# A change to a kernel

A Trainium2 kernel in raw Bass. Each change is traced through the code before it is run; then its result is given, and at the end why.

## The inputs

From the reference program:

~~~python
D_MODEL = 1024
BATCH = 1
SEQ = 1024
DEPTH = 2
N_META = 16
HEAD_DIM = 64
N_Q_HEADS = 16
N_KV_HEADS = 4
Q_PER_KV = N_Q_HEADS // N_KV_HEADS
D_ATTN = N_Q_HEADS * HEAD_DIM
D_KV = N_KV_HEADS * HEAD_DIM
WINDOW = 128
BLOCK = 128
ROPE_THETA = 10000.0
ATTN_SCALE = HEAD_DIM ** -0.5
NEG_INF = -1e30
D_SSM = D_MODEL // 2
SSM_GROUP = 16
N_SSM_GROUPS = D_SSM // SSM_GROUP
SSM_STATE = 64
DT_MIN = 1e-3
DT_MAX = 1e-1
D_FF = 4 * D_MODEL
RMS_EPS = 1e-6
D_IN = D_SSM + D_ATTN + 2 * D_KV + 2 * D_MODEL
kernel_name = "hybrid_s5_swa_sink_gated_block"
_drawn_inputs = setup_inputs
def setup_inputs(seed: int = 0) -> dict:
    key = jax.random.key(seed)
    ks = jax.random.split(key, 24)
    f32 = jnp.float32
    def nrm(k, shape, std):
        return std * jax.random.normal(k, shape, f32)
    G, N, C = N_SSM_GROUPS, SSM_STATE, SSM_GROUP
    a_im_init = math.pi * jnp.arange(N, dtype=f32)[None, None, :]
    return {
        "x": nrm(ks[0], (BATCH, SEQ, D_MODEL), 1.0),
        "meta_tokens": nrm(ks[1], (N_META, D_MODEL), 1.0),
        "norm_mix_pre": 1.0 + nrm(ks[2], (DEPTH, D_MODEL), 0.02),
        "norm_mix_post": 1.0 + nrm(ks[3], (DEPTH, D_MODEL), 0.02),
        "norm_mlp_pre": 1.0 + nrm(ks[4], (DEPTH, D_MODEL), 0.02),
        "norm_mlp_post": 1.0 + nrm(ks[5], (DEPTH, D_MODEL), 0.02),
        "w_in": nrm(ks[6], (DEPTH, D_MODEL, D_IN), D_MODEL ** -0.5),
        "ssm_a_re": -0.5 + nrm(ks[7], (DEPTH, G, N), 0.01),
        "ssm_a_im": a_im_init + nrm(ks[8], (DEPTH, G, N), 0.01),
        "ssm_log_dt": jax.random.uniform(ks[9], (DEPTH, G), f32, math.log(DT_MIN), math.log(DT_MAX)),
        "ssm_b_re": nrm(ks[10], (DEPTH, G, N, C), (2.0 * C) ** -0.5),
        "ssm_b_im": nrm(ks[11], (DEPTH, G, N, C), (2.0 * C) ** -0.5),
        "ssm_c_re": nrm(ks[12], (DEPTH, G, C, N), 0.5),
        "ssm_c_im": nrm(ks[13], (DEPTH, G, C, N), 0.5),
        "ssm_d": nrm(ks[14], (DEPTH, G, C), 1.0),
        "w_glu": nrm(ks[15], (DEPTH, D_SSM, D_SSM), D_SSM ** -0.5),
        "b_glu": nrm(ks[16], (DEPTH, D_SSM), 0.01),
        "attn_sinks": nrm(ks[17], (DEPTH, N_Q_HEADS), 0.5),
        "w_o_ssm": nrm(ks[18], (DEPTH, D_SSM, D_MODEL), D_SSM ** -0.5),
        "w_o_attn": nrm(ks[19], (DEPTH, D_ATTN, D_MODEL), D_ATTN ** -0.5),
        "w_out": nrm(ks[20], (DEPTH, D_MODEL, D_MODEL), D_MODEL ** -0.5),
        "w_up": nrm(ks[21], (DEPTH, D_MODEL, D_FF), D_MODEL ** -0.5),
        "w_down": nrm(ks[22], (DEPTH, D_FF, D_MODEL), D_FF ** -0.5),
    }
def setup_inputs(seed=0):
    import zlib
    import numpy as np
    out = dict(_drawn_inputs(seed))
    spreads = {}
    factors = {'norm_mix_post': 3.07,
     'norm_mlp_pre': 8.975,
     'norm_mlp_post': 9.74,
     'ssm_a_re': 64.0,
     'b_glu': 8.0,
     'attn_sinks': 8.0}
    for name, (base, spread) in spreads.items():
        noise = np.random.default_rng([zlib.crc32(name.encode()), seed]).standard_normal(out[name].shape)
        drawn = base * np.exp(spread * noise) if base else spread * noise
        out[name] = __import__('jax').numpy.asarray(drawn.astype(out[name].dtype))
    for name, factor in factors.items():
        out[name] = (out[name] * factor).astype(out[name].dtype)
    return out
~~~

## The kernel

This version passes the check below. Parts that the changes do not touch are left out, as marked.

~~~python
from contextlib import ExitStack
import numpy as np
import concourse.bass as bass
from concourse import mybir
P = 128
D = 1024
SEQ = 1024
NMETA = 16
DEPTH = 2
KD = D // P
L = SEQ + NMETA
NC3 = 3
CW = 348
LP = NC3 * CW
NBLK = SEQ // P
NH = 16
NKV = 4
HD = 64
G_S = 32
CG = 16
NS = 64
# ... lines 22 to 29 stand in the diff
SCALE = HD ** -0.5
KEYS = 288
KOFF = 144
NEG = -1e30
S_U, S_Q, S_K, S_V, S_G = 0, 4, 12, 14, 16
S_OA, S_GLU, S_OS, S_OUT, S_FF = 32, 40, 44, 52, 60
STRIPS = 124
A_PER, B_PER = 74, 54
A_INIT, B_INIT = 4, 4
# ... lines 39 to 43 left out
ds = bass.ds
# ... lines 45 to 60 left out
def build(nc, x, meta, norms, w_in, a_re, a_im, log_dt, b_re, b_im, c_re, c_im, d_skip, w_glu, b_glu, sinks,
          w_o_ssm, w_o_attn, w_out, w_up, w_down, cos_t, sin_t, mask_t, mask0_t, ident_t, out):
    with ExitStack() as ctx:
# ... lines 64 to 87 left out
        PW = at("pw", [P, CT + 1, NP, 2], M1 + 2752)
        PWs = at("pw_s", [P, CT + 1, NP, 2], M1 + 3040)
# ... lines 90 to 93 left out
        BB = at("b_bar", [P, 4, 2, CG], M1 + 4288)
        T1p = at("pool_t1", [P, P], M1 + 4416)
        T2p = at("pool_t2", [P, P], M1 + 4544)
# ... lines 97 to 105 left out
        Uch = at("u_chunk", [P, 8, NCH], R1)
        St = at("s5_state", [P, 4, 2, NCH + 1], R1 + 1040)
        MinT = at("m_in_t", [P, 4, 2, CT * CG], R1 + 2088)
        Min = at("m_in", [P, 4, 2, P], R1 + 3112)
        Mtoe = at("m_toe", [P, 8, P], R1 + 4136)
        W9 = at("w9", [P, 4, 2, (CT + 1) * CG], R1 + 5160)
        dsk = at("d_skip", [P, 8], R1 + 6312)
        Gs = at("g_small", [P, 8, P], R1 + 2088)
# ... lines 114 to 124 left out
        Bx = at("b_raw", [P, 4, 2, CG], R2 + 8096)
        Cc = at("c_conj", [P, 4, 2, CG], R2 + 8224)
        gst = at("gate_stage", [P, LP], R1 + 6320)
        Craw = at("c_raw", [P, 2, P], R1 + 7364)
# ... lines 129 to 131 left out
        PB = ctx.enter_context(nc.psum_tensor("ps_b", [P, 3, 512], F32))
        PC = ctx.enter_context(nc.psum_tensor("ps_c", [P, 2, 512], F32))
        PS = [PB[:, 0, :], PB[:, 1, :]]
        PT = [PB[:, 2, :], PC[:, 0, :]]
        PO = PC[:, 1, :]
        BK4 = [PB[:, 0, :], PB[:, 1, :], PB[:, 2, :], PC[:, 0, :]]
# ... lines 138 to 141 left out
        ud = dram("u_spill", (512, CT, NCH))
        yd = dram("y_spill", (512, CT, NCH))
        def sem(name):
            return ctx.enter_context(nc.semaphore(name))
# ... lines 146 to 166 left out
        x_stored = sem("x_stored")
        tab_loaded = sem("tab_loaded")
        u_copied = sem("u_copied")
        u_stored = [sem("u_stored0"), sem("u_stored1")]
        rot_ready = sem("rot_ready")
        rope_done = sem("rope_done")
# ... lines 173 to 176 left out
        stt_done = sem("stt_done")
# ... lines 178 to 180 left out
        tr_done = sem("tr_done")
        pt_act = sem("pt_act")
        pt_dve = sem("pt_dve")
        pv_done = sem("pv_done")
        y_out = sem("y_out")
        m0_done = [sem(f"meta_{k}") for k in ("scores", "max", "exp", "p", "tr", "pt", "pv", "y")]
# ... lines 187 to 189 left out
        b_loaded = sem("b_loaded")
        s5_min = sem("s5_min")
        s5_w = sem("s5_w")
# ... lines 193 to 198 stand in the diff
        s5_scan = sem("s5_scan")
        y_stored = sem("y_stored")
        yr_loaded = sem("yr_loaded")
# ... lines 202 to 215 left out
        passed = sem("passed")
# ... lines 217 to 219 left out
        block = ctx.enter_context(nc.Block())
        W = dict(
            w_in=w_in.rearrange("l r c -> (l r) c"), w_oa=w_o_attn.rearrange("l r c -> (l r) c"),
# ... lines 223 to 228 stand in the diff
            return PA if a_use(s) is not None else PB
        @block.sync
        def _(sp):
            sp.dma_start(ident[:, :], ident_t).then_inc(const_loaded, 16)
            sp.dma_start(XT[0:NMETA, 0, :], meta).then_inc(xtok_loaded, 16)
            for n in range(NBLK):
                sp.dma_start(XT[:, n + 1, :], x[n * P:(n + 1) * P, :]).then_inc(xtok_loaded, 16)
            for l in range(DEPTH):
                for i in range(4):
                    sp.dma_start(gains[:, l, i, :], norms[i][l].rearrange("(k p) -> p k", p=P), allow_slow_non_contiguous=True).then_inc(const_loaded, 16)
                sp.dma_start(bglu[:, l, :], b_glu[l].rearrange("(k p) -> p k", p=P), allow_slow_non_contiguous=True).then_inc(const_loaded, 16)
                sp.dma_start(sink[:, l, :], sinks[l].partition_broadcast(P)).then_inc(const_loaded, 16)
            sp.dma_start(mask0[0:NMETA, :], mask0_t).then_inc(const_loaded, 16)
            sp.wait_ge(w_split, 1)
            sp.dma_start(WRAW[:, 0, :, :], W["w_in"][0:D, 0:P].rearrange("(k p) c -> p k c", p=P)).then_inc(w_loaded[0], 16)
            with sp.Fori(0, DEPTH) as l:
                S = l * STRIPS
                def strip(s, par, rows, row0, col0, ks):
                    sp.wait_ge(w_split, s + 1)
                    sp.sem_inc(passed, 1)
                    sp.dma_start(WRAW[:, par, 0:ks, :],
                                 rows[ds(row0, ks * P), ds(col0, P)].rearrange("(k p) c -> p k c", p=P)
                                 ).then_inc(w_loaded[par], 16)
                def tables():
                    sp.wait_ge(h_ready, l * 16 + 8)
                    sp.dma_start(cosb[:, :], cos_t).then_inc(tab_loaded, 16)
                    sp.dma_start(sinb[:, :], sin_t).then_inc(tab_loaded, 16)
                    sp.dma_start(mask_cur[:, :], mask_t[0]).then_inc(tab_loaded, 16)
# ... lines 257 to 265 stand in the diff
                with sp.Fori(0, 2) as i:
                    for par in range(2):
                        strip(S + S_GLU + 2 * i + par, par, W["w_glu"], l * 512, (2 * i + par) * P, 4)
                with sp.Fori(0, 4) as i:
                    for par in range(2):
                        strip(S + S_OS + 2 * i + par, par, W["w_os"], l * 512, (2 * i + par) * P, 4)
                with sp.Fori(0, 4) as i:
# ... lines 273 to 285 left out
        def _(pe):
            pe.sem_inc(strip_done, 2)
            pe.sem_inc(sq_used, 2)
            pe.sem_inc(tr_done, 1)
            pe.wait_ge(const_loaded, 16 * 14)
            pe.wait_ge(xtok_loaded, 16 * (NBLK + 1))
# ... lines 292 to 298 left out
            with pe.Fori(0, DEPTH) as l:
                S, A, B = l * STRIPS, l * A_PER + A_INIT, l * B_PER + B_INIT
# ... lines 301 to 349 left out
                pe.sem_inc(passed, 1)
                for h in range(NH):
                    kv, hb = h // 4, HD * (h % 2)
# ... lines 353 to 356 left out
                pe.sem_inc(passed, 1)
# ... lines 358 to 363 left out
                pe.sem_inc(passed, 1)
                ptm = pt_sb[:, 0, 0:2, :].rearrange("p a b -> p (a b)").rearrange("p (v j g q) -> p v g j q", v=4, j=2, g=2)
                for kv in range(NKV):
                    for g in range(2):
                        mm = pe.matmul(PO[HD * g:HD * g + HD, kv * 32:kv * 32 + 32], vmeta[0:NMETA, kv * HD:(kv + 1) * HD],
                                       ptm[0:NMETA, kv, g, :, :], start=True, stop=True)
                mm.then_inc(m0_done[6], 1)
# ... lines 371 to 395 stand in the diff
                        for j in range(2):
# ... lines 397 to 418 stand in the diff
                            mm = pe.matmul(PT[g % 2][0:CG, p * P:(p + 1) * P], BB[gb:gb + NS, p, ri, :],
# ... lines 420 to 429 stand in the diff
                                mm = pe.matmul(BK4[p][NS * g2:NS * g2 + NS, ri * NCH:(ri + 1) * NCH],
# ... lines 431 to 441 stand in the diff
                        pe.matmul(o, Mtoe[:, g, :], Uch[:, g, :], start=True, stop=False)
# ... lines 443 to 458 stand in the diff
                            pe.wait_ge(free_a, A + 9 + gi + 4 * i + 1)
# ... lines 460 to 478 stand in the diff
                zl = BL[:, 4:8, :]
                strips(S_GLU, 4, 4, BL, zl, waits=lambda k: pe.wait_ge(z_ready, l * 4 + k + 1))
                strips(S_OS, 8, 4, XR, XR[:, 4:8, :], waits=lambda k: pe.wait_ge(z2_ready, l * 4 + k + 1))
# ... lines 482 to 491 left out
            A, B = DEPTH * A_PER + A_INIT, DEPTH * B_PER + B_INIT
            pe.wait_ge(x_ready, 16 * DEPTH + 1)
            for n in range(NBLK):
                ps, fr, u0 = (PA, free_a, A) if n % 2 == 0 else (PB, free_b, B)
                pe.wait_ge(fr, u0 + n // 2 + 1)
                for k in range(KD):
                    mm = pe.transpose(ps[:, k // 4, (k % 4) * P:(k % 4 + 1) * P],
                                      X[:, k, NMETA + n * P:NMETA + (n + 1) * P], ident[:, :])
# ... lines 500 to 506 stand in the diff
            def w_high(s, par):
                s2 = s[1]
                act.wait_ge(w_loaded[par], 16 * (s2 + 1))
                act.wait_ge(strip_done, s[0] + 1)
                act.activation(WHI[:, par, :, :], WRAW[:, par, :, :], ACT.Copy).then_inc(w_hi, 1)
            w_high((0, 0), 0)
            act.wait_ge(const_loaded, 16 * 14)
            act.activation(bgluh[:, :, :], bglu[:, :, :], ACT.Copy, scale=0.5)
            act.wait_ge(pool_init, 1)
            for k in range(KD):
# ... lines 517 to 519 left out
                act.activation(X[:, k, 0:NMETA], ps[:, 2, 0:NMETA], ACT.Copy).then_inc(fr, 1)
                act.wait_ge(fr, k // 2 + 2)
                act.drain()
                act.dma_start(xd[k], X[:, k, :]).then_inc(x_stored, 16)
            with act.Fori(0, DEPTH) as l:
                S, S2 = l * STRIPS, l * (STRIPS // 2)
                A, B = l * A_PER + A_INIT, l * B_PER + B_INIT
# ... lines 527 to 583 left out
                for par in range(2):
                    nxt(S_V + par, 0)
                    act.wait_ge(strip_done, S + S_V + par + 3)
# ... lines 587 to 592 left out
                act.wait_ge(rope_done, l * 10 + 11)
# ... lines 594 to 598 left out
                def stage(n):
                    act.activation(qst[:, :, :], QY[:, :, ds(NMETA + n * P, P)], ACT.Copy)
                    for sh in range(2):
                        for dh in range(2):
                            mm = act.activation(kst[HD * dh:HD * dh + HD, sh::2, 32:KEYS],
                                                kbuf[HD * sh:HD * sh + HD, :, ds(NMETA + n * P, 2 * P)], ACT.Copy)
                    mm.then_inc(stage_qk, 1)
# ... lines 606 to 608 left out
                act.activation(stat[0:NMETA, 5, :], stat[0:NMETA, 4, :], ACT.Exp).then_inc(m0_done[2], 1)
                act.wait_ge(m0_done[4], l + 1)
# ... lines 611 to 623 stand in the diff
                                           accum_out=stat[:, 3, g:g + 1])
                        act.activation(stat[:, 5, 0:4], stat[:, 4, 0:4], ACT.Exp).then_inc(exp_done, 1)
                        gi = u8 // 2
                        if u8 % 2 == 0:
                            w_high((S + S_G + gi + 4 * i + 1, S2 + S_G // 2 + (gi + 1) // 2 + 2 * i), (gi + 1) % 2)
                        else:
                            act.wait_ge(strip_done, S + S_G + gi + 4 * i + 3)
                            act.wait_ge(g_stored, 16 * (l * 16 + 4 * i + gi) + 16)
# ... lines 632 to 640 stand in the diff
                        act.wait_ge(tr_done, un + 2)
                        act.activation(pt_sb[:, 0, :, :], PT[0].rearrange("p (a b) -> p a b", a=4), ACT.Copy)
# ... lines 643 to 682 stand in the diff
                with act.Fori(0, KD) as k:
                    act.activation(HH[:, ds(k, 1), :], QY[:, ds(k, 1), :], ACT.Copy).then_inc(ys_hi, 1)
                act.wait_ge(yr_loaded, 64 * (l + 1))
                for k in range(4):
                    act.wait_ge(ge[1], l * 4 + k + 1)
                    act.activation(MT[:, 2, 0:L].rearrange("p (j t) -> p j t", t=CT),
                                   X[:, k, 0:L].rearrange("p (t j) -> p j t", t=CT), ACT.Square).then_inc(ge[0], 1)
                    act.wait_ge(ge[2], l * 4 + k + 1)
                    act.activation(MT[:, 3, 0:L], MT[:, 2, 0:L], ACT.Tanh, scale=0.7978845608028654).then_inc(ge[3], 1)
                    act.wait_ge(ev_f, l * EVF + k + 1)
                    act.activation(BL[:, k, :], X[:, 4 + k, :], ACT.Copy, scale=0.5).then_inc(ev_hi, 1)
# ... lines 694 to 696 left out
                with act.Fori(0, 2) as i:
                    for par in range(2):
                        nxt(S_GLU + par, i)
                        act.wait_ge(strip_done, S + S_GLU + par + 2 * i + 3)
# ... lines 701 to 704 left out
                        act.activation(XR[:, ds(2 * i + par, 1), :], MT[:, 3:4, :], ACT.Copy, scale=0.25).then_inc(ev_hi, 1)
# ... lines 706 to 776 left out
        def _(dve):
# ... lines 778 to 795 left out
            with dve.Fori(0, DEPTH) as l:
                S = l * STRIPS
                A, B = l * A_PER + A_INIT, l * B_PER + B_INIT
# ... lines 799 to 878 left out
                dve.tensor_tensor(pflat, pflat, st0[1].unsqueeze(2).to_broadcast([NMETA, NH, NMETA]), ALU.mult).then_inc(m0_done[3], 1)
                dve.wait_ge(m0_done[6], l + 1)
                dve.tensor_copy(QY[:, :, 0:NMETA], PO[:, 0:P].rearrange("p (t q) -> p t q", t=KD)).then_inc(m0_done[7], 1)
                def y_store(un, kv, n):
# ... lines 883 to 891 stand in the diff
                        for g in range(4):
                            dve.wait_ge(scores_done, 4 * un + g + 1)
                            dve.scalar_tensor_tensor(out=s_sb[:, g, :], in0=PS[g % 2][:, 0:KEYS], scalar=SCALE,
                                                     in1=mask[:, :], op0=ALU.mult, op1=ALU.add).then_inc(stt_done, 1)
# ... lines 896 to 898 left out
                        sk = sink[:, ds(l, 1), 4 * kv:4 * kv + 4].rearrange("p a b -> p (a b)")
# ... lines 900 to 905 left out
                        dve.wait_ge(exp_done, un + 1)
# ... lines 907 to 909 left out
                        dve.drain()
                        for g in range(4):
# ... lines 912 to 926 stand in the diff
                dve.wait_ge(yr_loaded, 64 * (l + 1))
                for k in range(4):
                    yr = X[:, k, 0:L].rearrange("p (t j) -> p j t", t=CT)
                    tk = lambda t: t.rearrange("p (j t) -> p j t", t=CT)
# ... lines 931 to 940 left out
                with dve.Fori(0, 4) as i:
                    for par in range(2):
                        w_low(S + S_OA + par + 1 + 2 * i, (par + 1) % 2)
                        t = 2 * i + par
                        dve.wait_ge(strip_done, S + S_OA + t + 3)
# ... lines 946 to 979 left out
                with dve.Fori(0, 4) as q:
# ... lines 981 to 987 left out
                    dve.sem_inc(passed, 1)
                    with dve.Fori(0, 4) as i:
                        for par in range(2):
                            t = 2 * i + par
                            w_low(S + S_FF + 8 + par + 1 + 2 * i + 16 * q, (par + 1) % 2)
                            dve.wait_ge(strip_done, S + S_FF + 8 + t + 16 * q + 3)
# ... lines 994 to 997 left out
        def _(pool):
            def await_(s, v):
                pool.wait_ge(s, v)
                pool.sem_inc(passed, 1)
            pool.sem_inc(mix_acc, 1)
            pool.sem_inc(y_stored, 128)
            pool.memset(ones[:, :], 1.0)
# ... lines 1005 to 1015 stand in the diff
                tt(t1, x, re_b, ALU.mult)
                tt(t2, x, im_b, ALU.mult)
                pool.drain()
                return tt(o, t1, t2[:, :, ::-1] if len(t2.shape) == 3 else t2[:, :, ::-1, :], op)
            with pool.Fori(0, DEPTH) as l:
                await_(h_ready, l * 16 + 8)
                await_(x_stored, 16 * (KD + 16 * l))
# ... lines 1023 to 1030 left out
                for t, v in ((are, a_pn[0]), (aim, a_pn[1])):
                    pool.dma_start(t, v[ds(l, 1), :, :].rearrange("o q p -> (o q) p"), allow_slow_non_contiguous=True).then_inc(s5_coef, 16)
                for g2 in range(2):
                    pool.dma_start(ldt[NS * g2:NS * g2 + NS, :], dt_v[ds(l, 1), g2, :].to_broadcast([NS, NP]), allow_slow_non_contiguous=True).then_inc(s5_coef, 16)
                await_(s5_coef, 64 * (l + 1))
# ... lines 1036 to 1120 left out
                await_(rope_done, l * 10 + 11)
                for k in range(2):
                    await_(u_stored[k], 16 * (2 * l + 2) + 16)
# ... lines 1124 to 1173 stand in the diff
                    def step(dst, src, k, n):
                        a1 = T1p[:, 0:8 * n].rearrange("p (a i c) -> p a i c", a=4, i=2)
                        a2 = T2p[:, 0:8 * n].rearrange("p (a i c) -> p a i c", a=4, i=2)
                        tab, tabs = P8[:, k, pr, :].rearrange("p o a i -> p (o a) i"), P8s[:, k, pr, :].rearrange("p o a i -> p (o a) i")
                        tt(a1, src, rb(tab, n), ALU.mult)
                        tt(a2, src, ib(tabs, n), ALU.mult)
                        pool.drain()
                        tt(a1, a1, a2[:, :, ::-1, :], ALU.subtract)
# ... lines 1182 to 1195 stand in the diff
                    pool.dma_start(X[:, k, 0:L], yd[k * P:(k + 1) * P, :, :].rearrange("c t j -> c (t j)")).then_inc(yr_loaded, 16)
                await_(g_stored, 16 * 16 * (l + 1) + 16)
                def gate(t, par):
                    pool.dma_start(MT[:, par:par + 1, :], gd[ds(t, 1), :, :].rearrange("o p w -> p o w")).then_inc(gate_loaded[par], 16)
                A, B = l * A_PER + A_INIT, l * B_PER + B_INIT
                for par in range(2):
                    gate(8 + par, par)
                with pool.Fori(1, 4) as i:
                    for par in range(2):
                        await_(free_a if par == 0 else free_b,
                                     (A + a_use(S_OA) if par == 0 else B + b_use(S_OA + 1)) + i + 1)
                        gate(8 + 2 * i + par, par)
                for par in range(2):
                    await_(free_a if par == 0 else free_b,
                                 (A + a_use(S_OA) if par == 0 else B + b_use(S_OA + 1)) + 4 + 1)
                    gate(par, par)
                with pool.Fori(1, 4) as i:
                    for par in range(2):
                        await_(free_a if par == 0 else free_b,
                                     (A + a_use(S_OS) if par == 0 else B + b_use(S_OS + 1)) + i + 1)
                        gate(2 * i + par, par)
                await_(mg_ready, l * KD + KD)
                for j in range(2):
                    if j == 1:
                        await_(h_ready, l * 16 + 16)
                        await_(x_stored, 16 * (2 * KD + 16 * l))
# ... lines 1222 to 1264 left out
~~~

## The check

Each version is built for the chip and then run in the instruction-level simulator with its race detector on. The run must end, and the outputs must be finite and agree with the reference within bounds. A version can fail by a data race, a semaphore race, a deadlock, NaN or inf, wrong values, a read of memory that it has not written, or a refusal by the build. The simulator fills memory that was never written with NaN and refuses most reads of bytes that still belong to an earlier tile. The race detector takes semaphore waits and drains, with what follows from them, as order. Queue order serves between TensorE's matmuls and transposes, except in the row-tile case below; on another engine it does not order a compute instruction's write after an earlier compute instruction's read, whatever the distance. It also counts as data races, when nothing orders them, two engines on one PSUM bank and 32-partition quadrant, reads included; two matmuls from different row tiles of one tiling mode into one bank and quadrant; and two Pool instructions in which different Q7 cores both read or both write the same 16 partitions, the cores being counted from each operand's start partition. A wait on an engine's compute instruction covers its earlier compute instructions. Most reads of SBUF or PSUM bytes last written under another tensor's name are refused, padding included.

## Change 1, to the kernel above

~~~diff
--- before.py
+++ after.py
@@ -22,8 +22,8 @@
 NP = G_S // 2
 CT = 8
 NCH = L // CT
-SEG, RUN = 10, 13
-assert SEG * RUN == NCH
+SEG, RUN = 13, 10
+assert SEG * RUN == NCH and (SEG - 1) % 3 == 0 and (RUN - 1) % 3 == 0
 NB = 4
 DFF = 4 * D
 EPS = 1e-6
@@ -193,6 +193,8 @@
         s5_cc = sem("s5_cc")
         s5_pe = sem("s5_pe")
         s5_ev = sem("s5_ev")
+        s5_out = sem("s5_out")
+        s5_out_ev = sem("s5_out_ev")
         s5_g = sem("s5_g")
         toe_loaded = sem("toe_loaded")
         u_loaded = sem("u_loaded")
@@ -223,6 +225,11 @@
             w_os=w_o_ssm.rearrange("l r c -> (l r) c"), w_glu=w_glu.rearrange("l r c -> (l r) c"),
             w_out=w_out.rearrange("l r c -> (l r) c"), w_up=w_up.rearrange("l r c -> (l r) c"),
             w_down=w_down.rearrange("l r c -> (l r) c"))
+        a_pn = [a.rearrange("l (p g) n -> l (g n) p", g=2) for a in (a_re, a_im)]
+        dt_v = log_dt.rearrange("l (p g) -> l g p", g=2)
+        b_v = [t.rearrange("l (k p g) n c -> (l k) (g n) p c", k=NB, g=2) for t in (b_re, b_im)]
+        c_v = [t.rearrange("l (k g) c n -> (l k) (g c) n", k=NB) for t in (c_re, c_im)]
+        d_v = d_skip.rearrange("l (k g) c -> (l k) c g", k=NB)
         def v3(t):
             return t.rearrange("p (c w) -> p c w", c=NC3)
         def pset(s):
@@ -257,9 +264,43 @@
                     sp.dma_start(mask_rest[:, :], mask_t[1]).then_inc(tab_loaded, 16)
                 strip(S + 1, 1, W["w_in"], l * D, P, KD)
                 tables()
-                with sp.Fori(1, 16) as i:
+                with sp.Fori(1, 8) as i:
                     for par in range(2):
                         strip(S + 2 * i + par, par, W["w_in"], l * D, (2 * i + par) * P, KD)
+                def coef_loads(b):
+                    one = lambda v: v[ds(b, 1), :, :].rearrange("o q n -> (o q) n")
+                    for ri in range(2):
+                        sp.dma_start(Bx[:, :, ri, :], b_v[ri][ds(b, 1), :, :, :].rearrange("o q p c -> (o q) p c")).then_inc(b_loaded, 16)
+                        for dup in range(2):
+                            sp.dma_start(Craw[:, ri, NS * dup:NS * dup + NS], one(c_v[ri])).then_inc(b_loaded, 16)
+                    sp.dma_start(dsk[0:CG, :], one(d_v), allow_slow_non_contiguous=True).then_inc(b_loaded, 16)
+                def gate_strips(i, lo, hi):
+                    for j in range(lo, hi):
+                        strip(S + S_G + 4 * i + j, j % 2, W["w_in"], l * D, (S_G + 4 * i + j) * P, KD)
+                sp.wait_ge(x_stored, 16 * (KD + 16 * l))
+                for k in range(2):
+                    sp.wait_ge(u_stored[k], 16 * (2 * l + 2) + 16)
+                sp.sem_inc(passed, 1)
+                coef_loads(l * NB)
+                def attention_loads(i, last=False):
+                    b = l * NB + i
+                    gate_strips(i, 0, 2)
+                    sp.wait_ge(rope_done, l * 10 + 11)
+                    sp.wait_ge(y_stored, 128 * b + 128)
+                    sp.sem_inc(passed, 1)
+                    for t in range(CT):
+                        sp.dma_start(Uch[CG * t:CG * t + CG, :, :],
+                                     ud[ds(i * P, P), t, :].rearrange("(g c) j -> c g j", g=8)).then_inc(u_loaded, 16)
+                    gate_strips(i, 2, 4)
+                    sp.wait_ge(s5_g, b + 1)
+                    sp.sem_inc(passed, 1)
+                    for t in range(CT):
+                        sp.dma_start(Mtoe[CG * t:CG * t + CG, :, CG * t:P], Gs[0:CG, :, 0:P - CG * t]).then_inc(toe_loaded, 16)
+                    if not last:
+                        coef_loads(b + 1)
+                with sp.Fori(0, NB - 1) as i:
+                    attention_loads(i)
+                attention_loads(NB - 1, last=True)
                 with sp.Fori(0, 4) as i:
                     for par in range(2):
                         strip(S + S_OA + 2 * i + par, par, W["w_oa"], l * D, (2 * i + par) * P, KD)
@@ -371,25 +412,25 @@
                 def scores(un, kv, n, ev=None):
                     if kv == 0:
                         pe.wait_ge(stage_qk, l * 9 + 2 + n)
+                    if ev is not None:
+                        pe.wait_ge(*ev)
                     for g in range(4):
                         hb = HD * (g % 2)
                         pe.wait_ge(stt_done, 4 * un + g + 1)
-                        if ev is not None and g < 2:
-                            pe.wait_ge(s5_ev, ev)
                         pe.matmul(PS[g % 2][:, 0:KEYS], qst[hb:hb + HD, 2 * kv + g // 2, :], kst[hb:hb + HD, kv, :],
                                   start=True, stop=True).then_inc(scores_done, 1)
                 def transposes(un, ev=None):
                     pe.wait_ge(p_ready, un + 1)
                     if ev is not None:
-                        pe.wait_ge(s5_ev, ev)
+                        pe.wait_ge(*ev)
                     for g in range(4):
                         pe.transpose(PT[0][:, g * P:(g + 1) * P], s_sb[:, g, 32:160], ident[:, :])
                         pe.transpose(PT[1][:, g * P:(g + 1) * P], s_sb[:, g, 160:288], ident[:, :])
-                    pe.wait_ge(y_out, un + 1)
                     pe.transpose(PO[:, 256:384], pm_sb[:, :, :].rearrange("p a b -> p (a b)"), ident[:, :]).then_inc(tr_done, 1)
                 def pv(un, kv):
                     pe.wait_ge(pt_act, un + 1)
                     pe.wait_ge(pt_dve, un + 1)
+                    pe.wait_ge(y_out, un + 1)
                     vc = slice(kv * HD, kv * HD + HD)
                     for hf in range(2):
                         o = PO[HD * hf:HD * hf + HD, 0:256]
@@ -397,22 +438,25 @@
                             pe.matmul(o, vst[:, j, vc], pt_sb[:, j, hf::2, :], start=(j == 0), stop=False)
                         mm = pe.matmul(o, vmeta[:, vc], ptm_sb[:, hf::2, :], start=False, stop=True)
                     mm.then_inc(pv_done, 1)
-                def s5_a0(b):
+                def banks_free(un):
+                    pe.wait_ge(stt_done, 4 * un + 6)
+                    pe.wait_ge(pt_act, un)
+                    pe.wait_ge(pt_dve, un)
+                    pe.sem_inc(passed, 1)
+                def s5_a0(b, un):
                     pe.wait_ge(b_loaded, 112 * (b + 1))
+                    pe.wait_ge(stt_done, 4 * un + 6)
                     for ri in range(2):
                         mm = pe.transpose(PS[0][:, ri * P:(ri + 1) * P], Craw[:, ri, :], ident[:, :])
                     mm.then_inc(s5_pe, 1)
                 def s5_a(b, un):
-                    pe.wait_ge(s5_ev, 4 * b + 2)
                     pe.wait_ge(s5_min, b + 1)
+                    pe.wait_ge(s5_w, b + 1)
+                    banks_free(un)
                     for p in range(4):
                         for ri in range(2):
                             i = 2 * p + ri
                             pe.transpose(PS[i // 4][:, (i % 4) * P:(i % 4 + 1) * P], MinT[:, p, ri, :], ident[:, :])
-                    pe.wait_ge(s5_w, b + 1)
-                    pe.wait_ge(pt_act, un + 1)
-                    pe.wait_ge(pt_dve, un + 1)
-                    pe.sem_inc(passed, 1)
                     for g in range(8):
                         gb, p = NS * (g % 2), g // 2
                         for ri in range(2):
@@ -420,10 +464,9 @@
                                            W9[gb:gb + NS, p, ri, 0:P], start=(ri == 0), stop=(ri == 1))
                     mm.then_inc(s5_pe, 1)
                 def s5_b(b, un):
-                    pe.wait_ge(s5_ev, 4 * b + 3)
+                    pe.wait_ge(s5_ev, 3 * b + 2)
                     pe.wait_ge(u_loaded, 128 * (b + 1))
-                    pe.wait_ge(pt_act, un + 1)
-                    pe.wait_ge(pt_dve, un + 1)
+                    banks_free(un)
                     for p in range(4):
                         for g2 in range(2):
                             for ri in range(2):
@@ -431,11 +474,10 @@
                                                Min[:, p, ri, NS * g2:NS * g2 + NS], Uch[:, 2 * p + g2, :],
                                                start=True, stop=True)
                     mm.then_inc(s5_pe, 1)
-                def s5_c(b, un):
+                def s5_c(b):
                     pe.wait_ge(s5_scan, b + 1)
                     pe.wait_ge(toe_loaded, 128 * (b + 1))
-                    pe.wait_ge(pt_act, un + 1)
-                    pe.wait_ge(pt_dve, un + 1)
+                    pe.sem_inc(passed, 1)
                     for g in range(8):
                         p, gb = g // 2, NS * (g % 2)
                         o = BK4[2 * (g % 2) + p // 2][:, (p % 2) * NCH:(p % 2 + 1) * NCH]
@@ -443,16 +485,18 @@
                         for ri in range(2):
                             mm = pe.matmul(o, W9[gb:gb + NS, p, ri, CG:CG + P], St[gb:gb + NS, p, ri, 0:NCH],
                                            start=False, stop=(ri == 1))
-                    mm.then_inc(s5_pe, 1)
+                    mm.then_inc(s5_out, 1)
                 pe.wait_ge(m0_done[7], l + 1)
                 pe.sem_inc(passed, 1)
-                with pe.Fori(0, NB) as i:
+                def attention(i, first=False):
                     b = l * NB + i
                     for u8 in range(8):
                         kv = u8 % NKV
                         un = l * 32 + 8 * i + u8
-                        ev = {0: 4 * b + 1, 1: 4 * b + 2, 3: 4 * b + 3, 4: 4 * b + 4}.get(u8)
-                        scores(un, kv, 2 * i + u8 // NKV, ev)
+                        ev = {0: (s5_ev, 3 * b + 1), 3: (s5_ev, 3 * b + 2), 4: (s5_ev, 3 * b + 3)}
+                        if not first:
+                            ev[1] = (s5_out_ev, b)
+                        scores(un, kv, 2 * i + u8 // NKV, ev.get(u8 - 1))
                         gi = u8 // 2
                         if u8 % 2 == 0:
                             pe.wait_ge(w_split, S + S_G + gi + 4 * i + 3)
@@ -460,19 +504,24 @@
                             ksteps(PA, gi % 2, range(0, 4), HH, HL, 0, KD)
                         else:
                             ksteps(PA, gi % 2, range(4, 8), HH, HL, 0, KD).then_inc(strip_done, 1)
-                        if u8 > 0:
+                        if u8 == 0:
+                            s5_a0(b, un)
+                        elif u8 == 1 and not first:
+                            banks_free(un)
+                            s5_c(b - 1)
+                        elif u8 == 3:
+                            s5_a(b, un)
+                        elif u8 == 4:
+                            s5_b(b, un)
+                        if not (first and u8 == 0):
                             pv(un - 1, (kv - 1) % NKV)
-                        transposes(un, ev)
-                        if u8 == 0:
-                            s5_a0(b)
-                        elif u8 == 2:
-                            s5_a(b, un)
-                        elif u8 == 3:
-                            s5_b(b, un)
-                        elif u8 == 7:
-                            pv(un, kv)
-                            s5_c(b, un)
-                pe.wait_ge(s5_ev, 4 * NB * (l + 1) + 1)
+                        transposes(un, ev.get(u8) if u8 else None)
+                attention(0, first=True)
+                with pe.Fori(1, NB) as i:
+                    attention(i)
+                pv(l * 32 + 31, NKV - 1)
+                s5_c(l * NB + NB - 1)
+                pe.wait_ge(s5_out_ev, NB * (l + 1))
                 pe.wait_ge(y_out, l * 32 + 33)
                 pe.sem_inc(passed, 1)
                 strips(S_OA, 8, KD, HH, HL, waits=lambda k: pe.wait_ge(ys_ready, l * KD + k + 1))
@@ -500,7 +549,6 @@
                 mm.then_inc(out_tr, 1)
         @block.scalar
         def _(act):
-            act.sem_inc(s5_ev, 1)
             for k in range(2):
                 act.sem_inc(u_stored[k], 16)
             act.sem_inc(g_stored, 16)
@@ -611,13 +659,23 @@
                 act.activation(pt_sb[0:NMETA, 0, 0:2, :], PT[0][0:NMETA, 0:256].rearrange("p (a b) -> p a b", a=2),
                                ACT.Copy).then_inc(m0_done[5], 1)
                 act.wait_ge(m0_done[6], l + 1)
-                with act.Fori(0, NB) as i:
+                def s5_outputs(i):
+                    b = l * NB + i
+                    act.wait_ge(s5_out, b + 1)
+                    for p in (2, 3, 0, 1):
+                        g0 = 4 * (p % 2) + p // 2
+                        mm = act.activation(Uch[:, g0:g0 + 3:2, :], BK4[p][:, 0:2 * NCH].rearrange(
+                            "p (a b) -> p a b", a=2), ACT.Copy)
+                    mm.then_inc(s5_out_ev, 1)
+                    act.wait_ge(s5_out_ev, b + 1)
+                    for t in range(CT):
+                        act.dma_start(yd[ds(i * P, P), t, :].rearrange("(g c) j -> c g j", g=8),
+                                      Uch[CG * t:CG * t + CG, :, :]).then_inc(y_stored, 16)
+                def attention(i, first=False, last=False):
                     b = l * NB + i
                     for u8 in range(8):
                         kv = u8 % NKV
                         un = l * 32 + 8 * i + u8
-                        if u8 == 0:
-                            stage(2 * i)
                         act.wait_ge(m_ready, un + 1)
                         for g in range(4):
                             act.activation(s_sb[:, g, :], s_sb[:, g, :], ACT.Exp, bias=stat[:, 2, g:g + 1],
@@ -632,9 +690,33 @@
                             act.activation(v3(gst[:, :]), PA[:, :, 0:CW], ACT.Tanh, scale=0.5).then_inc(free_a, 1)
                             act.wait_ge(free_a, A + 9 + gi + 4 * i + 2)
                             act.dma_start(gd[ds(4 * i + gi, 1), :, :].rearrange("o p w -> p (o w)"), gst[:, :]).then_inc(g_stored, 16)
-                        if u8 == 3:
+                        if kv == NKV - 1 and not (last and u8 == 7):
                             act.wait_ge(scores_done, 4 * un + 4)
-                            stage(2 * i + 1)
+                            stage(2 * i + (u8 + 1) // NKV)
+                        if u8 == 0:
+                            act.wait_ge(s5_pe, 3 * b + 1)
+                            for ri in range(2):
+                                for g2 in range(2):
+                                    src = PS[0][NS * g2:NS * g2 + NS, ri * P:(ri + 1) * P].rearrange(
+                                        "q (p g c) -> q p g c", p=4, g=2)[:, :, g2, :]
+                                    mm = act.activation(Cc[NS * g2:NS * g2 + NS, :, ri, :], src, ACT.Copy,
+                                                        scale=1.0 - 2.0 * ri)
+                            mm.then_inc(s5_ev, 1)
+                        elif u8 == 1 and not first:
+                            s5_outputs(i - 1)
+                        elif u8 == 3:
+                            act.wait_ge(s5_pe, 3 * b + 2)
+                            for hf in range(2):
+                                act.activation(Gs[0:CG, hf::2, :],
+                                               PT[hf][0:CG, :].rearrange("p (a b) -> p a b", a=4), ACT.Copy)
+                            act.activation(Min[:, :, :, :].rearrange("q p r w -> q (p r w)").rearrange("q (c w) -> q c w", c=2),
+                                           PB[:, 0:2, :], ACT.Copy).then_inc(s5_ev, 1)
+                        elif u8 == 4:
+                            act.wait_ge(s5_pe, 3 * b + 3)
+                            for p in (2, 3, 0, 1):
+                                mm = act.activation(St[:, p, :, 1:NCH + 1], BK4[p][:, 0:2 * NCH].rearrange(
+                                    "p (a b) -> p a b", a=2), ACT.Copy)
+                            mm.then_inc(s5_ev, 1)
                         if kv == 0:
                             act.wait_ge(pv_done, un + 1)
                             act.activation(vst[:, :, :], Vb[:, ds(2 * i + u8 // 4, 2), :], ACT.Copy)
@@ -643,40 +725,12 @@
                         for g in range(4):
                             mm = act.activation(ptm_sb[32 * g:32 * g + 32, g, :], PO[32 * g:32 * g + 32, 256:384], ACT.Copy)
                         mm.then_inc(pt_act, 1)
-                        if u8 == 0:
-                            act.wait_ge(s5_pe, 4 * b + 1)
-                            for ri in range(2):
-                                for g2 in range(2):
-                                    src = PS[0][NS * g2:NS * g2 + NS, ri * P:(ri + 1) * P].rearrange(
-                                        "q (p g c) -> q p g c", p=4, g=2)[:, :, g2, :]
-                                    mm = act.activation(Cc[NS * g2:NS * g2 + NS, :, ri, :], src, ACT.Copy,
-                                                        scale=1.0 - 2.0 * ri)
-                            mm.then_inc(s5_ev, 1)
-                        elif u8 == 2:
-                            act.wait_ge(s5_pe, 4 * b + 2)
-                            act.activation(Min[:, :, :, :].rearrange("q p r w -> q (p r w)").rearrange("q (c w) -> q c w", c=2),
-                                           PB[:, 0:2, :], ACT.Copy)
-                            for hf in range(2):
-                                mm = act.activation(Gs[0:CG, hf::2, :],
-                                                    PT[hf][0:CG, :].rearrange("p (a b) -> p a b", a=4), ACT.Copy)
-                            mm.then_inc(s5_ev, 1)
-                        elif u8 == 3:
-                            act.wait_ge(s5_pe, 4 * b + 3)
-                            for p in range(4):
-                                mm = act.activation(St[:, p, :, 1:NCH + 1], BK4[p][:, 0:2 * NCH].rearrange(
-                                    "p (a b) -> p a b", a=2), ACT.Copy)
-                            mm.then_inc(s5_ev, 1)
-                        elif u8 == 7:
-                            act.wait_ge(s5_pe, 4 * b + 4)
-                            for p in range(4):
-                                g0 = 4 * (p % 2) + p // 2
-                                mm = act.activation(Uch[:, g0:g0 + 3:2, :], BK4[p][:, 0:2 * NCH].rearrange(
-                                    "p (a b) -> p a b", a=2), ACT.Copy)
-                            mm.then_inc(s5_ev, 1)
-                            act.wait_ge(s5_ev, 4 * b + 5)
-                            for t in range(CT):
-                                act.dma_start(yd[ds(i * P, P), t, :].rearrange("(g c) j -> c g j", g=8),
-                                              Uch[CG * t:CG * t + CG, :, :]).then_inc(y_stored, 16)
+                stage(0)
+                attention(0, first=True)
+                with act.Fori(1, NB - 1) as i:
+                    attention(i)
+                attention(NB - 1, last=True)
+                s5_outputs(NB - 1)
                 act.wait_ge(strip_done, S + 31 + 3)
                 act.wait_ge(y_out, l * 32 + 33)
                 act.sem_inc(passed, 1)
@@ -883,9 +937,9 @@
                     dve.wait_ge(pv_done, un + 2)
                     dve.tensor_copy(QY[:, 2 * kv:2 * kv + 2, ds(NMETA + n * P, P)],
                                     PO[:, 0:256].rearrange("p (a b) -> p a b", a=2)).then_inc(y_out, 1)
-                with dve.Fori(0, NB) as i:
+                def attention(i, first=False):
                     for u8 in range(8):
-                        kv, n = u8 % NKV, 2 * i + u8 // NKV
+                        kv = u8 % NKV
                         un = l * 32 + 8 * i + u8
                         mask = mask_cur if u8 < 4 else mask_rest
                         dve.wait_ge(tr_done, un + 1)
@@ -912,15 +966,17 @@
                             dve.tensor_scalar(s_sb[:, g, :], s_sb[:, g, :], stat[:, 1, g:g + 1], None, ALU.mult)
                         dve.drain()
                         dve.tensor_copy(pm_sb[:, :, :], s_sb[:, :, 0:32]).then_inc(p_ready, 1)
-                        if u8 > 0:
+                        if not (first and u8 == 0):
                             y_store(un - 1, (kv - 1) % NKV, 2 * i + (u8 - 1) // NKV)
                         dve.wait_ge(tr_done, un + 2)
                         dve.tensor_copy(pt_sb[:, 1, :, :], PT[1].rearrange("p (a b) -> p a b", a=4)).then_inc(pt_dve, 1)
                         if u8 % 2 == 0:
                             gi = u8 // 2
                             w_low(S + S_G + gi + 4 * i + 1, (gi + 1) % 2)
-                        if u8 == 7:
-                            y_store(un, kv, n)
+                attention(0, first=True)
+                with dve.Fori(1, NB) as i:
+                    attention(i)
+                y_store(l * 32 + 31, NKV - 1, NBLK - 1)
                 with dve.Fori(0, KD) as k:
                     dve.wait_ge(ys_hi, l * KD + k + 1)
                     split_low(HL[:, ds(k, 1), :], QY[:, ds(k, 1), :], HH[:, ds(k, 1), :], 1.0, ys_ready)
@@ -1005,11 +1061,6 @@
             pool.memset(X[:, :, L:LP], 0.0)
             pool.drain()
             pool.sem_inc(pool_init, 1)
-            a_pn = [a.rearrange("l (p g) n -> l (g n) p", g=2) for a in (a_re, a_im)]
-            dt_v = log_dt.rearrange("l (p g) -> l g p", g=2)
-            b_v = [t.rearrange("l (k p g) n c -> (l k) (g n) p c", k=NB, g=2) for t in (b_re, b_im)]
-            c_v = [t.rearrange("l (k g) c n -> (l k) (g c) n", k=NB) for t in (c_re, c_im)]
-            d_v = d_skip.rearrange("l (k g) c -> (l k) c g", k=NB)
             def tt(o, a, b, op):
                 return pool.tensor_tensor(o, a, b, op)
             def cmul(o, x, re_b, im_b, t1, t2, op=ALU.subtract):
@@ -1124,50 +1175,40 @@
                 pool.memset(Mtoe[:, :, :], 0.0)
                 pool.memset(St[:, :, :, 0], 0.0)
                 pool.drain()
-                with pool.Fori(0, NB) as i:
-                    b = l * NB + i
-                    pr = ds(4 * i, 4)
-                    one = lambda v: v[ds(b, 1), :, :].rearrange("o q n -> (o q) n")
-                    for ri in range(2):
-                        pool.dma_start(Bx[:, :, ri, :], b_v[ri][ds(b, 1), :, :, :].rearrange("o q p c -> (o q) p c")).then_inc(b_loaded, 16)
-                        for dup in range(2):
-                            pool.dma_start(Craw[:, ri, NS * dup:NS * dup + NS], one(c_v[ri])).then_inc(b_loaded, 16)
-                    pool.dma_start(dsk[0:CG, :], one(d_v), allow_slow_non_contiguous=True).then_inc(b_loaded, 16)
-                    await_(y_stored, 128 * b + 128)
-                    for t in range(CT):
-                        pool.dma_start(Uch[CG * t:CG * t + CG, :, :],
-                                       ud[ds(i * P, P), t, :].rearrange("(g c) j -> c g j", g=8)).then_inc(u_loaded, 16)
+                t1 = T1p[:, :].rearrange("p (a i c) -> p a i c", a=4, i=2)
+                t2 = T2p[:, :].rearrange("p (a i c) -> p a i c", a=4, i=2)
+                def rb(tab, n):
+                    return tab[:, :, 0:1].to_broadcast([P, 4, 2]).unsqueeze(3).to_broadcast([P, 4, 2, n])
+                def ib(tab, n):
+                    return tab.unsqueeze(3).to_broadcast([P, 4, 2, n])
+                def input_matrices(i):
+                    b, pr = l * NB + i, ds(4 * i, 4)
                     await_(b_loaded, 112 * (b + 1))
-                    t1 = T1p[:, :].rearrange("p (a i c) -> p a i c", a=4, i=2)
-                    t2 = T2p[:, :].rearrange("p (a i c) -> p a i c", a=4, i=2)
-                    def rb(tab, n):
-                        return tab[:, :, 0:1].to_broadcast([P, 4, 2]).unsqueeze(3).to_broadcast([P, 4, 2, n])
-                    def ib(tab, n):
-                        return tab.unsqueeze(3).to_broadcast([P, 4, 2, n])
                     cmul(BB[:, :, :, :], Bx[:, :, :, :], rb(FB[:, pr, :], CG), ib(FBs[:, pr, :], CG), t1, t2)
                     pool.drain()
                     for t in range(CT):
                         e = CT - 1 - t
-                        mm = cmul(MinT[:, :, :, CG * t:CG * t + CG], BB[:, :, :, :], rb(PW[:, e, pr, :], CG),
-                                  ib(PWs[:, e, pr, :], CG), t1, t2)
+                        cmul(MinT[:, :, :, CG * t:CG * t + CG], BB[:, :, :, :], rb(PW[:, e, pr, :], CG),
+                             ib(PWs[:, e, pr, :], CG), t1, t2)
                         pool.drain()
                     pool.sem_inc(s5_min, 1)
-                    await_(s5_ev, 4 * b + 2)
+                def batch(i):
+                    b, pr = l * NB + i, ds(4 * i, 4)
+                    await_(s5_ev, 3 * b + 1)
+                    if not isinstance(i, int) or i > 0:
+                        await_(s5_out, b)
                     for t in range(CT + 1):
                         cmul(W9[:, :, :, CG * t:CG * t + CG], Cc[:, :, :, :], rb(PW[:, t, pr, :], CG),
                              ib(PWs[:, t, pr, :], CG), t1, t2, ALU.add)
                         pool.drain()
                     pool.sem_inc(s5_w, 1)
-                    await_(s5_ev, 4 * b + 3)
+                    await_(s5_ev, 3 * b + 2)
                     tg = T1p[0:CG, :].rearrange("p (g c) -> p g c", g=8)
                     tt(tg, dsk[0:CG, :].unsqueeze(2).to_broadcast([CG, 8, CG]),
                        ident[0:CG, 0:CG].unsqueeze(1).to_broadcast([CG, 8, CG]), ALU.mult)
                     pool.drain()
                     tt(Gs[0:CG, :, 0:CG], Gs[0:CG, :, 0:CG], tg, ALU.add).then_inc(s5_g, 1)
-                    await_(s5_g, b + 1)
-                    for t in range(CT):
-                        pool.dma_start(Mtoe[CG * t:CG * t + CG, :, CG * t:P], Gs[0:CG, :, 0:P - CG * t]).then_inc(toe_loaded, 16)
-                    await_(s5_ev, 4 * b + 4)
+                    await_(s5_ev, 3 * b + 3)
                     sv = St[:, :, :, 1:NCH + 1].rearrange("q p i (s r) -> q p i s r", s=SEG)
                     def at_r(r, s0, s1):
                         return sv[:, :, :, s0:s1, r].rearrange("q p i s o -> q p i (s o)")
@@ -1182,14 +1223,23 @@
                         pool.drain()
                         tt(dst, dst, a1, ALU.add)
                         pool.drain()
-                    with pool.Fori(1, RUN) as r:
-                        step(at_r(ds(r, 1), 0, SEG), at_r(ds(r - 1, 1), 0, SEG), ds(1, 1), SEG)
-                    with pool.Fori(1, SEG) as s:
+                    with pool.Fori(0, (RUN - 1) // 3) as r3:
+                        for k in range(1, 4):
+                            step(at_r(ds(3 * r3 + k, 1), 0, SEG), at_r(ds(3 * r3 + k - 1, 1), 0, SEG), ds(1, 1), SEG)
+                    with pool.Fori(0, (SEG - 1) // 3) as s3:
                         ends = sv[:, :, :, :, RUN - 1]
-                        step(ends[:, :, :, ds(s, 1)], ends[:, :, :, ds(s - 1, 1)], ds(RUN, 1), 1)
-                    with pool.Fori(0, RUN - 1) as r:
-                        step(at_r(ds(r, 1), 1, SEG), at_r(ds(RUN - 1, 1), 0, SEG - 1), ds(r + 1, 1), SEG - 1)
+                        for k in range(1, 4):
+                            step(ends[:, :, :, ds(3 * s3 + k, 1)], ends[:, :, :, ds(3 * s3 + k - 1, 1)], ds(RUN, 1), 1)
+                    with pool.Fori(0, (RUN - 1) // 3) as r3:
+                        for k in range(3):
+                            step(at_r(ds(3 * r3 + k, 1), 1, SEG), at_r(ds(RUN - 1, 1), 0, SEG - 1), ds(3 * r3 + k + 1, 1), SEG - 1)
                     pool.sem_inc(s5_scan, 1)
+                input_matrices(0)
+                with pool.Fori(0, NB - 1) as i:
+                    batch(i)
+                    await_(toe_loaded, 128 * (l * NB + i + 1))
+                    input_matrices(i + 1)
+                batch(NB - 1)
                 await_(y_stored, 128 * NB * (l + 1) + 128)
                 await_(y_out, l * 32 + 33)
                 for k in range(4):
~~~

### Trace

1. Hunks in order.
 - `SEG, RUN` 10,13 → 13,10, with the assert extended. Pool scan shapes only.
 - New semaphores `s5_out`, `s5_out_ev`.
 - Views `a_pn`..`d_v` move to build scope.
 - SP: `w_in` strips 2..15 stay in the loop. Strips 16..31 move into `attention_loads`, beside `coef_loads` (Bx, Craw, dsk), the Uch loads and the Mtoe loads taken over from Pool.
 - PE `scores`, `transposes`, `pv`: `ev` is now a pair; `pe.wait_ge(y_out, un + 1)` leaves `transposes` and enters `pv`.
 - PE `banks_free`, `s5_a0`, `s5_a`, `s5_b`, `s5_c`: new waits, PB banks 0-2 and PC bank 0. `s5_ev` now counts three per batch.
 - PE loop: first trip peeled; `pv(un - 1)` also at u8 = 0; `s5_c(b-1)` at u8 = 1.
 - ACT: initial `s5_ev` increment removed; S5 evacuations moved before the P copies; `stage` issued earlier; `s5_outputs` split off.
 - DVE: the same peel; `y_store` of the last unit moves to the next trip or past the loop.
 - Pool: DMAs removed, `input_matrices` and `batch` split, scan loops unrolled by 3.

2. Scan shapes. 13*10 = 130 = 1040/8 = `NCH`; 12 and 9 are both divisible by 3. The first loop takes r = 3*r3+k, from 1..3 up to 7..9. Segment ends run s = 1..12. The last loop takes r = 0..8 with power r+1. `step` needs 8*13 = 104 of 128 columns in T1p. All fit.

3. Can SP's new waits starve the pipeline before attention? Strip s waits `w_split` s+1. Strip 0 goes out at `w_split` 1 and strip 1 at 2, so the count starts at 2 and strip s needs the split of s-2. Strip 16 stands behind `x_stored` and `u_stored`, which belong to stores of early strips. Strip 17 needs the split of 15. Strip 18 needs 16 and strip 19 needs 17, which is split at u8 = 0. After the Mtoe loads come strips 20 and 21; ACT's `w_high` at u8 = 6 needs 20. SP reaches it after `s5_g`, which Pool gives after `s5_ev` 3b+2, which ACT gives at u8 = 3. PE's `s5_a` at u8 = 3 needs `s5_min` and `s5_w`, neither behind SP's `s5_g` wait. No cycle.

4. Counts. `coef_loads` issues 2*(1+2)+1 = 7 DMAs = 112, matching `b_loaded`. u8 = 0, 3, 4 each give one `s5_pe` and one `s5_ev`: b = 0 gives 1, 2, 3 and b = 1 gives 4, 5, 6. Waits 3b+1, 3b+2, 3b+3 match with no initial value, so removing `act.sem_inc(s5_ev, 1)` fits. `s5_out` reaches b+1 at `s5_c(b)`; Pool's `await_(s5_out, b)` before rewriting W9 means batch b-1 has been consumed.

5. Are the S5 banks free? `stt_done` begins at 2 by the form of the `scores` wait: two buffers, 4*un+g+1. Then 4*un+6 means all four `scalar_tensor_tensor` reads of unit un are over, so PS is free. `pt_act` un and `pt_dve` un mean that the copies of unit un-1 are over, so PT is free. For `s5_a0` only PS[0] is written, so the `stt_done` wait suffices. After evacuation, `scores` at u8 = 1 takes `s5_ev` 3b+1. At u8 = 3, `transposes` takes 3b+2; at u8 = 4, 3b+3. At u8 = 1 of later batches, `transposes` takes `s5_out_ev` b, which is the evacuation of b-1. Banks PB 0-2 and PC 0 close.

6. Buffer reuse. `coef_loads(b+1)` follows `s5_g` b+1: Pool has read dsk and Bx by then, and PE has read Craw before `s5_ev` 3b+1. Uch is loaded for batch b after `y_stored` 128*b+128, whose initial 128 is `pool.sem_inc(y_stored, 128)`, so the stores of b-1 have landed. At the third trip of the SP loop (b = 2) the wait is 384, the initial value plus two batches. This closes.

7. The remaining bank is PO = `PC[:, 1, :]`: pv writes columns 0:256, the transpose of `pm_sb` writes 256:384. Their 512-column bank is one, on all four quadrants. Its users per unit are PE (pv, transpose), ACT (`ptm_sb` from `PO[32 * g:32 * g + 32, 256:384]`) and DVE (`y_store` from `PO[:, 0:256]`). The Skill's PSUM page states that two engines on one bank and quadrant collide whichever columns they touch, and tells the author to guard by bank.

8. Units of the semaphores. `y_out` ends at `l * 32 + 33`, so it starts at 1, and `y_out` un+1 means `y_store(un-1)` is done. `y_store(un-1)` waits `pv_done` (un-1)+2 = un+1, which with the same start of 1 means `pv(un-1)` is done; ACT's wait for `pv_done` un+1 before overwriting vst agrees.

9. Unit 1 by hand (l = 0, i = 0, u8 = 1). PE: `scores(1)`, ksteps, then `pv(0)`, which waits `pt_act` 1, `pt_dve` 1 and `y_out` 1 (initial) and gives `pv_done`. Then `transposes(1)`: `pe.wait_ge(p_ready, 2)`; `ev.get(1)` is None on the first trip; eight transposes go into PT; then `pe.transpose(PO[:, 256:384], ...)`, with no wait in front. DVE: `tensor_copy(pm_sb...).then_inc(p_ready, 1)` for unit 1, and after it `y_store(0, ...)`, waiting `pv_done` 2 and reading `PO[:, 0:256]`.

10. Does anything else put the PO transpose after that DVE read? `p_ready` 2 is incremented before `y_store(0)` in DVE's order, so it covers nothing of the read. The next PE wait on `y_out` 2 is in `pv(1)`, a unit later and behind the transpose. `tr_done` runs the other way: DVE waits for it only after `y_store`. At u8 = 3 and 4 the `ev` waits are on ACT's `s5_ev`, also not on DVE's read. The old code had `pe.wait_ge(y_out, un + 1)` directly before this transpose and so ordered it. The question does not close: a PE write and a DVE read share bank PC 1 and all quadrants, unordered.

11. A second pair from the same move: ACT's `ptm_sb` copy of unit 1 waits `tr_done` 3, which no longer implies that `y_store(0)` is done, so ACT and DVE reads of PO can meet too. A middle trip (i = 1, u8 = 0, un = 8) has the same form: `pv(7)`, then `transposes(8)` with `None`, beside `y_store(7)`. The last unit, 31, has it too. After the loop, `pv(31)` waits `y_out` 32 and `y_store(31)` follows with no more transposes, so the tail is sound.

12. Unit 0 is sound: PE waits `m0_done[7]`, DVE's read of PO for the meta rows, before the attention starts. The race is therefore met first in unit 1, in straight-line code.

13. Weighing. Deadlock and counts close, the S5 banks close, and the shapes fit. The missing order on PO exists for every unit after the first, since no wait path leads from the DVE read to the PE transpose, whatever the timing. The columns differ, but the check counts banks. The forecast is a data race on PSUM bank PC 1 between `transposes(1)` and `y_store(0)`.

Verdict before the run: it fails with a data race (chance of passing: 4 in 100).

### Result

The version failed with a data race.

~~~text
PsumBankConflict: PSUM bank conflict (core 0): DVE READ(ps_c) and the earlier PE WRITE(ps_c) both use PSUM bank 7, partitions 0-31, and nothing orders them: the earlier instruction is PE instruction #1682 and engine DVE is only synchronized with PE instructions through #1673.
Prior Instruction I-1752 :  PE Matmult out=[dt.float32@ps_c_set+768:[[1024, 128], [1, 128]]] in=[dt.float32@ident_58_set:[[128, 128], [1, 128]], dt.float32@pm_sb_80_set:[[128, 128], [1, 128]]] start_tensor_calc=True stop_tensor_calc=True is_transpose=True tile_size=(128, 128) tile_position=(0, 0)  update:S[tr_done]++1
Current Instruction I-6868 : DVE TensorCopy wait:S[pv_done]>=R[DVE_tmp_6543] out=[dt.float32@qy_81_set+16:[[8352, 128], [1044, 2], [1, 128]]] in=[dt.float32@ps_c_set+512:[[1024, 128], [1, 256]]]  update:S[y_out]++1
~~~

## Trying a fix

Steps 9 and 10 found it. PE #1682 is the `pm_sb` transpose at `ps_c` offset 768; DVE's copy at 512 with `update:S[y_out]++1` is `y_store`, synchronized only through PE #1673. The transpose needs its `y_out` wait back, which also closes step 11.

~~~diff
--- before.py
+++ after.py
@@ -427,4 +427,5 @@
                         pe.transpose(PT[0][:, g * P:(g + 1) * P], s_sb[:, g, 32:160], ident[:, :])
                         pe.transpose(PT[1][:, g * P:(g + 1) * P], s_sb[:, g, 160:288], ident[:, :])
+                    pe.wait_ge(y_out, un + 1)
                     pe.transpose(PO[:, 256:384], pm_sb[:, :, :].rearrange("p a b -> p (a b)"), ident[:, :]).then_inc(tr_done, 1)
                 def pv(un, kv):
~~~

The transpose of unit un now follows `y_store(un - 1)`, and `tr_done` carries that order to ACT's read. DVE needs only the already issued `pv(un - 1)` for that store, so no cycle arises and no count changes. The wait kept in `pv` is redundant. The remaining risk is a hidden second fault, likely in the early `coef_loads`, which no longer wait for `rope_done` before writing shared R1 and R2 space. Chance of passing: 77 in 100.

The patched version failed with a data race.

~~~text
RaceCondition: Single-core race (core 0)
WRITE(pool_t1_78) without proper synchronization with prior op READ(pool_t1_78) which is Pool instruction #165, but this WRITE is only synchronized with Pool instructions through #164.
Prior Instruction I-8830 :  PL TensorTensor out=[dt.float32@g_small_96_set:[[1024, 16], [128, 8], [1, 16]]] in=[dt.float32@g_small_96_set:[[1024, 16], [128, 8], [1, 16]], dt.float32@pool_t1_78_set:[[128, 16], [1, 128]]] op=AluOpType.add  update:S[s5_g]++1
Current Instruction I-8840 :  PL TensorTensor out=[dt.float32@pool_t1_78_set:[[128, 128], [1, 104]]] in=[dt.float32@s5_state_90_set:R[Pool_tmp_8847][[1048, 128], [131, 8], [10, 13]], dt.float32@p8_73_set:R[Pool_tmp_8849][[352, 128], [2, 4], [0, 2], [0, 13]]] op=AluOpType.mult 
~~~

### A second try, on top of the first

The first fault is gone; this one was hidden behind it. The prior instruction, Pool #165, is the add of `batch` before the scan: it reads `tg`, a view of `T1p`, into `Gs` and increments `s5_g`. The current write, 128 partitions by 104 columns, is the first `mult` into `a1` of `step` (8 * 13 columns of `T1p`). The `drain` before the add orders only through #164. Before the change, Pool ran `await_(s5_g, b + 1)` before its Mtoe DMAs, which also ordered that add before the scan. The change moved DMAs and wait to SP and left Pool only `s5_ev` 3b+3, which ACT gives without waiting for `s5_g`. Pool needs its own wait there. The other printed `T1p` reuses in `input_matrices`, the W9 loop and `step` have drains between them.

~~~diff
--- before.py
+++ after.py
@@ -1210,4 +1210,5 @@
                     pool.drain()
                     tt(Gs[0:CG, :, 0:CG], Gs[0:CG, :, 0:CG], tg, ALU.add).then_inc(s5_g, 1)
+                    await_(s5_g, b + 1)
                     await_(s5_ev, 3 * b + 3)
                     sv = St[:, :, :, 1:NCH + 1].rearrange("q p i (s r) -> q p i s r", s=SEG)
~~~

`s5_g` reaches b+1 from the add itself, so the wait covers its read of `T1p` and cannot deadlock; SP still waits on the same count, and the next increment follows Pool's own wait. No total that a wait counts changes. The run now gets past the scan into untested ground: `s5_c` at u8 = 1, the peeled trips, the second layer's early `coef_loads`. Their printed orders close, but left-out lines keep some risk. Chance of passing: 75 in 100.

The patched version passed the check.

The passing run bears out both missing orders; the second hunk was tested only on top of the first, and nothing was run on a chip. The patch cures both faults and adds no needless order. It gives up the PO transpose running beside the previous unit's `y_store`, and leaves a redundant wait in `pv`. The guess at shared space behind `coef_loads` showed no fault.

## Why change 1 failed

Disjoint columns do not help: by the check's text and the Trainium skill's PSUM page, two engines on one bank and quadrant must be ordered. Before the change, the `y_out` wait directly before the transpose gave that order.

For `T1p` the rule is the check's own: Pool's queue order does not put a write after an earlier read. Before the change, Pool's wait on the `s5_g` of its own add protected the scratch tile. Both operands start at partition 0, so one Q7 core serves partitions 0-15 of both instructions, and it starts the scan's write only after it has finished its share of the add. The second hunk therefore satisfies the check, and nothing here shows that a chip would go wrong at `T1p` without it.

A run on a chip could go wrong at `PO`. That page reports `PSUM_COLLISION`, status 1004, and wrong data for colliding readers when the accesses overlap. This version on a chip: not run.

The trace in hindsight. Step 10 decided it, with step 9's trip through unit 1.

Step 3 is false for later batches: `s5_min` and `s5_w` "neither behind SP's `s5_g` wait". For b = 1, `s5_min` needs `b_loaded` 224, filled by `coef_loads(1)` after SP's wait for `s5_g` 1. That belongs to the previous batch, so there is still no cycle. The step also puts `x_stored` down to stores of early strips. In the first layer the count that SP waits for comes from ACT's eight stores of `X` before the layer loop, so this changes nothing either.

Step 13's "every unit after the first" is too wide: unit 32, first of the second layer, follows PE's wait for `y_out` 33.

The trace also missed the order on `T1p`, which the second run reported: step 1's Pool line leaves out the lost `await_(s5_g, b + 1)`, and step 6's buffer reuse does not list `T1p`.

Initial counts of `y_out`, `pv_done`, `stt_done` and `w_split` were inferred, their starting increments being left out. Step 11's ACT–DVE pair is absent from the patched version, since `tr_done` there again implies `y_store(un-1)`.

To carry over. When a change moves or removes a semaphore wait, list every pair of conflicting accesses that the wait ordered, on its own engine too, including two engines' accesses to one PSUM bank and quadrant in disjoint columns, and see that something still orders each pair.
